# A change to a kernel

A Trainium2 kernel in raw Bass. Each change is traced through the code before it is run; then its result is given, and at the end why.

## The inputs

From the reference program:

~~~python
D_MODEL = 2048
BATCH = 1
SEQ = 512
DEPTH = 2
CHUNK = 64
EPS = 1e-6
NUM_BUCKETS = 32
MAX_DISTANCE = 1024
N_ATTN_HEADS = 16
A_HEADS = N_ATTN_HEADS
A_KV_HEADS = 4
A_HEAD_DIM = D_MODEL // 32
A_WIDTH = A_HEADS * A_HEAD_DIM
A_KV_WIDTH = A_KV_HEADS * A_HEAD_DIM
A_WINDOW = 128
B_HEADS = 4
B_QK_DIM = D_MODEL // 16
B_V_DIM = D_MODEL // 8
B_QK_WIDTH = B_HEADS * B_QK_DIM
B_V_WIDTH = B_HEADS * B_V_DIM
B_CONV = 4
C_HEADS = N_ATTN_HEADS
C_HEAD_DIM = D_MODEL // 16
C_WIDTH = C_HEADS * C_HEAD_DIM
C_LATENT = D_MODEL // 4
C_IDX_HEADS = 8
C_IDX_DIM = D_MODEL // 32
C_TOPK_MAX = 256
C_QUERY_BLOCK = 128
EVEN_WIDTHS = (A_WIDTH, A_KV_WIDTH, A_KV_WIDTH, A_WIDTH,
               B_QK_WIDTH, B_QK_WIDTH, B_V_WIDTH, B_HEADS, B_HEADS, B_V_WIDTH, B_V_WIDTH)
EVEN_IN = sum(EVEN_WIDTHS)
EVEN_OUT = A_WIDTH + B_V_WIDTH
ODD_WIDTHS = (C_WIDTH, C_LATENT, C_IDX_HEADS * C_IDX_DIM, C_IDX_DIM, C_IDX_HEADS, C_WIDTH)
ODD_IN = sum(ODD_WIDTHS)
def setup_inputs(seed: int = 0) -> dict:
    key = jax.random.key(seed)
    ks = jax.random.split(key, 24)
    ne = (DEPTH + 1) // 2
    no = DEPTH // 2
    f32 = jnp.float32
    def nrm(k, shape, scale):
        return jax.random.normal(k, shape, f32) * scale
    def gain(k, shape):
        return 1.0 + 0.02 * jax.random.normal(k, shape, f32)
    return {
        'x': nrm(ks[0], (BATCH, SEQ, D_MODEL), 1.0),
        'rel_bias': nrm(ks[1], (NUM_BUCKETS, N_ATTN_HEADS), 0.3),
        'norm_even': gain(ks[2], (ne, D_MODEL)),
        'w_in_even': nrm(ks[3], (ne, D_MODEL, EVEN_IN), D_MODEL ** -0.5),
        'a_q_norm': gain(ks[4], (ne, A_HEAD_DIM)),
        'a_k_norm': gain(ks[5], (ne, A_HEAD_DIM)),
        'a_sinks': nrm(ks[6], (ne, A_HEADS), 0.5),
        'b_conv_w': nrm(ks[7], (ne, B_CONV, 2 * B_QK_WIDTH), B_CONV ** -0.5),
        'b_conv_b': nrm(ks[8], (ne, 2 * B_QK_WIDTH), 0.02),
        'b_i_bias': nrm(ks[9], (ne, B_HEADS), 0.1),
        'b_f_bias': jnp.linspace(3.0, 6.0, B_HEADS, dtype=f32)[None, :] + nrm(ks[10], (ne, B_HEADS), 0.1),
        'b_out_norm': gain(ks[11], (ne, B_V_WIDTH)),
        'w_out_even': nrm(ks[12], (ne, EVEN_OUT, D_MODEL), EVEN_OUT ** -0.5),
        'norm_odd': gain(ks[13], (no, D_MODEL)),
        'w_in_odd': nrm(ks[14], (no, D_MODEL, ODD_IN), D_MODEL ** -0.5),
        'c_kv_norm': gain(ks[15], (no, C_LATENT)),
        'c_w_uk': nrm(ks[16], (no, C_LATENT, C_HEAD_DIM), C_LATENT ** -0.5),
        'c_w_uv': nrm(ks[17], (no, C_HEADS, C_LATENT, C_HEAD_DIM), C_LATENT ** -0.5),
        'c_q_norm': gain(ks[18], (no, C_HEAD_DIM)),
        'c_k_norm': gain(ks[19], (no, C_HEAD_DIM)),
        'w_out_odd': nrm(ks[20], (no, C_WIDTH, D_MODEL), C_WIDTH ** -0.5),
    }
def setup_inputs(seed=0):
    import zlib
    import numpy as np
    out = dict(_drawn_inputs(seed))
    spreads = {}
    factors = {'norm_even': 4.534,
     'a_q_norm': 8.0,
     'a_k_norm': 8.0,
     'a_sinks': 8.0,
     'b_conv_b': 8.0,
     'b_i_bias': 200.0,
     'b_out_norm': 7.924,
     'norm_odd': 4.739,
     'c_kv_norm': 8.0,
     'c_q_norm': 8.0,
     'c_k_norm': 8.0}
    for name, (base, spread) in spreads.items():
        noise = np.random.default_rng([zlib.crc32(name.encode()), seed]).standard_normal(out[name].shape)
        drawn = base * np.exp(spread * noise) if base else spread * noise
        out[name] = __import__('jax').numpy.asarray(drawn.astype(out[name].dtype))
    for name, factor in factors.items():
        out[name] = (out[name] * factor).astype(out[name].dtype)
    return out
~~~

## The kernel

This version passes the check below. Parts that the changes do not touch are left out, as marked.

~~~python
from contextlib import ExitStack
import numpy as np
import concourse.bass as bass
from concourse import mybir
F32 = mybir.dt.float32
F32R = mybir.dt.float32r
BF16 = mybir.dt.bfloat16
BYTES = {F32: 4, F32R: 4, BF16: 2}
ALU = mybir.AluOpType
ACT = mybir.ActivationFunctionType
AX = mybir.AxisListType.X
P = 128
D = 2048
T = 512
KT = D // P
# ... lines 16 to 21 stand in the diff
M_HEADS, M_QK, M_V = 4, 128, 256
C_HEADS, C_DIM, C_LAT, C_IH, C_ID, TOPK = 16, 128, 512, 8, 64, 128
LT = C_LAT // P
K0 = 0
GATES = 4
A0 = 5
M0 = A0 + 2 * A_PAIRS
E0 = M0 + 8 * M_HEADS
# ... lines 30 to 37 stand in the diff
def _cols(n):
    global NCOL
    NCOL += n
    return NCOL - n
G_EVEN = _cols(KT)
# ... lines 43 to 45 left out
G_LAT = _cols(LT)
G_CQ = _cols(1)
G_CK = _cols(1)
SINKS = _cols(8 * A_PAIRS)
# ... lines 50 to 54 left out
NBUCKET = 32
class Panel:
    def __init__(self, base, j=0, per=0):
        self.n = base + per * j
        self.slot = base % 2
        self.fills = base // 2 + (per // 2) * j + 1
        self.primed = not isinstance(self.n, int) or self.n >= 2
class OwnSteps:
    def __init__(self, eng, sem):
        self.eng, self.sem, self.base, self.k = eng, sem, 0, 0
    def mark(self, ins):
        ins.then_inc(self.sem, 1)
        self.k += 1
    def settle(self):
        self.eng.wait_ge(self.sem, self.base + self.k)
    def link(self, ins):
        self.mark(ins)
        self.settle()
    def enter(self, i, first, per):
        self.start = self.base + self.k
        self.base, self.k, self.per = self.start + (i - first) * per, 0, per
    def leave(self, count):
        assert self.k == self.per, (self.k, self.per)
        self.base, self.k = self.start + count * self.per, 0
# ... lines 79 to 96 left out
EVEN, ODD = Unit(True), Unit(False)
def trunk_program(nc, panels, xT, cols_in, const_src, onehot_in, rel_in, wuk_src, outT):
# ... lines 99 to 107 left out
    def zone(start):
        at = [start]
# ... lines 110 to 115 left out
        place.at = at
# ... lines 117 to 121 left out
    raw = [fixed(f"raw{i}", [P, KT, P]) for i in range(2)]
    wh = [fixed(f"wh{i}", [P, KT, P], F32R) for i in range(2)]
    wl = [fixed(f"wl{i}", [P, KT, P], F32R) for i in range(2)]
# ... lines 125 to 138 left out
    iwt = fixed("iwt", [P, TT, C_IH])
    v8 = fixed("v8", [P, 8])
    region = top[0]
# ... lines 142 to 184 left out
    zm.at[0] = early_end
# ... lines 186 to 199 left out
    q_c = zo("q_c", [P, T])
    zf_c = zo("zf_c", [P, T])
    s_o = zo.at[0]
    S_c = zo("S_c", [P, 1280])
    pt_o = zo.at[0]
# ... lines 205 to 207 left out
    sq_c = zo("sq_c", [P, T])
    mask_c = zo("mask_c", [P, 1280], BF16)
    th_c = os_c
    zq = zone(s_o)
    kfc = zq("kfc", [P, T])
    zq = zone(pt_o)
    ksqc = zq("ksqc", [P, T])
    krc = zq("krc", [P, T])
    zq = zone(region)
# ... lines 217 to 225 stand in the diff
    latf = zx("latf", [P, LT, T])
    sc = zx("sc", [P, 1152])
    wuk = zx("wuk", [P, LT, C_DIM])
    assert zx.at[0] <= xs_at + 4 * KT * T
    zt = zone(region)
# ... lines 231 to 235 left out
    SC_AT = {1: 0, 2: 256, 3: 640}
# ... lines 237 to 239 left out
    ones = const[:, ONES:ONES + P]
# ... lines 241 to 243 left out
    with ExitStack() as ctx:
        B = [ctx.enter_context(nc.psum_tensor(f"B{i}", [P, T], F32)) for i in range(8)]
        def sem(name):
            return ctx.enter_context(nc.semaphore(name))
        raw_in = [sem("raw_in0"), sem("raw_in1")]
        (hi_done, lo_done, mm_done, evac_done, h_hi, h_lo, const_in, tab_in, tab_mm, tab_sb, tab_out, toep_out,
         x_sq, x_ss, ss_mm, ss_rt, setup, identb_ok, rstd_ok) = map(sem, (
             "hi_done lo_done mm_done evac_done h_hi h_lo const_in tab_in tab_mm tab_sb tab_out toep_out "
             "x_sq x_ss ss_mm ss_rt setup identb_ok rstd_ok").split())
        x_in = [sem(f"x_in{i}") for i in range(4)]
        (ksq_ok, kss_mm, krt_ok, kd_ok, vT_mm, vA_ok, gate_f, gate_u, gate_a, acol_mm, acol_ok) = map(sem, (
            "ksq_ok kss_mm krt_ok kd_ok vT_mm vA_ok gate_f gate_u gate_a acol_mm acol_ok").split())
        (sq_ok, qss_mm, rtq_ok, lg_mm, bias_in, negm_ok, sk_ok, p_ok, pt_mm, pt_ok, pv_mm, os_ok, oT_mm, cat_ok,
         th_ok) = map(sem, ("sq_ok qss_mm rtq_ok lg_mm bias_in negm_ok sk_ok p_ok pt_mm pt_ok pv_mm os_ok oT_mm "
                            "cat_ok th_ok").split())
        (m_par, m_conv, m_cth, m_qk, m_bc, m_st, m_T, m_E, m_sel, m_P, m_vT, m_vA, m_gth, m_num, m_h, m_hsq, m_ss,
         m_rtk, m_cat, m_em) = map(sem, ("m_par m_conv m_cth m_qk m_bc m_st m_T m_E m_sel m_P m_vT m_vA m_gth m_num m_h "
                                   "m_hsq m_ss m_rtk m_cat m_em").split())
        res_in = [sem("res_in0"), sem("res_in1")]
        x1_out = sem("x1_out")
        y_out = [sem("y_out0"), sem("y_out1")]
        (iw_mm, iw_ok, isc_mm, rl_ok, rl_used, lsq_ok, lss_mm, lrt_ok, lat_ok, lath_ok, latl_ok, ck_mm, ckf_ok,
         cksq_ok, ckss_mm, ckrt_ok, kk_ok, mask_ok, x1_ss, wuk_in) = map(sem, (
             "iw_mm iw_ok isc_mm rl_ok rl_used lsq_ok lss_mm lrt_ok lat_ok lath_ok latl_ok ck_mm ckf_ok "
             "cksq_ok ckss_mm ckrt_ok kk_ok mask_ok x1_ss wuk_in").split())
        dve_own, act_own, pool_own = sem("dve_own"), sem("act_own"), sem("pool_own")
        def u_of(u, j):
            return j if u.even else A_PAIRS + j
        def pt_of(u, j):
            return 4 * j if u.even else 4 * A_PAIRS + ODD.banks * j
        block = ctx.enter_context(nc.Block())
        @block.sync
        def _(sp):
            def load(pn):
                if pn.primed:
                    sp.wait_ge(lo_done, pn.n - 1)
                sp.dma_start(raw[pn.slot][:, :, :].rearrange("p k c -> p (k c)"),
# ... lines 281 to 293 left out
        def _(pool):
# ... lines 295 to 306 left out
            for c in range(1, 4):
                pool.wait_ge(x_sq, c + 1)
                pool.tensor_tensor(ss4[:, :, :], ss4[:, :, :], sq4[:, :, :], ALU.add).then_inc(x_ss, 1)
# ... lines 310 to 322 left out
            with pool.Fori(1, M_HEADS + 1) as made:
                pool.wait_ge(cat_ok, A_PAIRS)
                pool.wait_ge(m_E, made)
                for s in range(TT):
                    blk = E[:, EOFF[s]:EOFF[s] + P]
                    last = pool.affine_select(out=blk, in_=blk, pattern=[[1, P]], compare_op=ALU.is_ge, fill=0.0,
                                              base=0, channel_multiplier=-1)
# ... lines 330 to 337 left out
            def even_out(i, last=False):
                for s in range(2):
                    m = 2 * i + s
                    pool.wait_ge(evac_done, E0 + m + 1)
                    pool.dma_start(x1T[bass.ds(m, 1), :, :].rearrange("a p n -> p (a n)"),
                                   xs[:, bass.ds(m, 1), :].rearrange("p a n -> p (a n)")).then_inc(x1_out, 16)
# ... lines 344 to 346 left out
                    own.link(pool.tensor_tensor(ptmp[:, :], tile, tile, ALU.mult))
                    add = pool.tensor_tensor(ssum[:, :], ssum[:, :], ptmp[:, :], ALU.add)
                    add.then_inc(x1_ss, 1) if last and s else own.link(add)
            with pool.Fori(0, KT // 2 - 1) as i:
# ... lines 351 to 353 left out
            even_out(KT // 2 - 1, last=True)
            pool.wait_ge(x1_out, 16 * KT)
            pool.wait_ge(h_lo, 3 * KT)
            pool.dma_start(wuk[:, :, :], wuk_src).then_inc(wuk_in, 16)
            def load_bias_c(h):
# ... lines 359 to 364 stand in the diff
            pool.wait_ge(pv_mm, A_PAIRS + C_HEADS)
            load_res(x1T, 0, 0)
            load_res(x1T, 1, 1)
            def odd_out(i, last=False):
                for s in range(2):
# ... lines 370 to 375 left out
            with pool.Fori(0, KT // 2 - 1) as i:
# ... lines 377 to 381 left out
        def _(pe):
            def mm(out, lhsT, rhs, start=True, stop=True):
                return nc.tensor.matmul(out, lhsT, rhs, start=start, stop=stop)
            def main_panel(pn, conv=None, between=None):
                pe.wait_ge(lo_done, pn.n + 1)
                if pn.primed:
                    pe.wait_ge(evac_done, pn.n - 1)
                acc, w1, w2 = B[pn.slot], wh[pn.slot], wl[pn.slot]
                for k in range(KT):
                    if between and k in between:
                        between[k]()
                    if conv is not None:
                        pe.wait_ge(h_lo, KT * conv + k + 1)
                    mm(acc[:, :], w1[:, k, :], hh[:, k, :], k == 0, False)
                    mm(acc[:, :], w1[:, k, :], hl[:, k, :], False, False)
                    last = mm(acc[:, :], w2[:, k, :], hh[:, k, :], False, k == KT - 1)
                last.then_inc(mm_done, 1)
# ... lines 399 to 403 left out
            def logits(u, j):
                q, sq, k = (None, sq_a, kd) if u.even else (q_c, sq_c, kk)
                pe.wait_ge(sq_ok, u_of(u, j) + 1)
# ... lines 407 to 411 left out
                for b, t, h, w, bank, c, _ in u.blocks:
                    dst = B[bank][:, c:c + w]
# ... lines 414 to 423 left out
            def transpose_weights(u, j):
                S = S_a if u.even else S_c
                pe.wait_ge(p_ok, u_of(u, j) + 1)
                n = len(u.pv)
                for i, (b, s, _) in enumerate(u.pv):
                    last = nc.tensor.transpose(B[2 + i // 4][:, (i % 4) * P:(i % 4 + 1) * P], S[:, s:s + P], ident)
                    if i % 4 == 3 or i == n - 1:
                        last.then_inc(pt_mm, 1)
            def weighted_values(u, j):
                PT, n = PT_a if u.even else PT_c, len(u.pv)
                for i, (b, _, vt) in enumerate(u.pv):
                    if i % 4 == 0:
                        pe.wait_ge(pt_ok, pt_of(u, j) + i // 4 + 1)
                    if u.even:
                        rhs = vA[:, vt, bass.ds((j // 2) * A_DIM, A_DIM)]
                    else:
                        rhs = V[:, vt, bass.ds(j * C_DIM, C_DIM)]
# ... lines 441 to 446 stand in the diff
            pe.wait_ge(const_in, 32)
            pe.wait_ge(tab_in, 32)
            mm(B[2][0:16, 0:512], rel_sb[:, :], once[:, 0:512])
            mm(B[3][0:16, 0:NREL - 512], rel_sb[:, :], once[:, 512:NREL]).then_inc(tab_mm, 1)
            def sum_squares():
                pe.wait_ge(x_ss, 3)
                for k in range(4):
                    last = mm(B[7][:, :], ones, ss4[:, k, :], k == 0, k == 3)
                last.then_inc(ss_mm, 1)
            main_panel(Panel(0), conv=0)
            main_panel(Panel(1), between={8: sum_squares})
            main_panel(Panel(2))
            for p in range(2):
                if p:
                    main_panel(Panel(3))
                pe.wait_ge(ksq_ok, p + 1)
                mm(B[2 + p][:, :], block1, ksq[p][:, :]).then_inc(kss_mm, 1)
            pe.wait_ge(evac_done, 3)
            transpose4(B[4], vf[0]).then_inc(vT_mm, 1)
            main_panel(Panel(4))
            pe.wait_ge(evac_done, 4)
            transpose4(B[5], vf[1]).then_inc(vT_mm, 1)
            def gate_columns():
                pe.wait_ge(gate_a, 1)
                for t in range(TT):
                    last = nc.tensor.transpose(B[7][:, 4 * t:4 * t + 4], ga[:, t * P:(t + 1) * P], ident[0:4, 0:4])
                last.then_inc(acol_mm, 1)
            main_panel(Panel(5))
            main_panel(Panel(6), between={8: gate_columns})
            pe.wait_ge(kd_ok, 2)
            pe.wait_ge(setup, 1)
            pe.wait_ge(identb_ok, 1)
# ... lines 479 to 500 stand in the diff
                    pe.wait_ge(gate_a, 2)
                mm(B[5][:, :], selcur[:, :], rows[:, 0, :])
                mm(B[6][:, :], selcur[:, :], rows[:, 1, :]).then_inc(m_bc, 1)
                pe.wait_ge(m_qk, 2 * h + 2)
                for s, (bank, c) in enumerate([(2, 0), (3, 0), (4, 0), (3, 384)]):
                    last = mm(B[bank][:, c:c + T - s * P], ks[:, s * P:(s + 1) * P], qs[:, s * P:T])
                last.then_inc(m_st, 1)
                main_panel(pn[3])
                if first:
                    pe.wait_ge(cat_ok, A_PAIRS)
                pe.wait_ge(evac_done, pn[2].n + 1)
                transpose4(B[7], mvf[0]).then_inc(m_vT, 1)
                main_panel(pn[4])
# ... lines 514 to 516 left out
                main_panel(pn[5])
# ... lines 518 to 534 left out
            with pe.Fori(1, M_HEADS) as h:
                head(h)
            main_panel(Panel(E0), conv=1)
            main_panel(Panel(E0 + 1))
            with pe.Fori(1, KT // 2) as i:
                main_panel(Panel(E0, i, 2))
                main_panel(Panel(E0 + 1, i, 2))
            main_panel(Panel(IKW), conv=2)
            pe.wait_ge(x1_ss, 1)
            mm(B[7][:, :], ones, ssum[:, :]).then_inc(ss_mm, 1)
            main_panel(Panel(IKW + 1))
            main_panel(Panel(IKW + 2))
            pe.wait_ge(evac_done, IKW + 1)
            pe.wait_ge(ss_rt, 2)
            for t in range(TT):
                last = nc.tensor.transpose(B[7][:, C_IH * t:C_IH * (t + 1)], iwf[:, t * P:(t + 1) * P],
                                           ident[0:C_IH, 0:C_IH])
            last.then_inc(iw_mm, 1)
# ... lines 553 to 579 stand in the diff
                if g == 0:
                    pe.wait_ge(latl_ok, LT)
                    pe.wait_ge(evac_done, U0)
                    pe.wait_ge(rl_ok, 3 * C_IH)
                if g >= 2:
                    pe.wait_ge(evac_done, pn.n - 1)
                w1 = wh[pn.slot][:, :, :].rearrange("p (c a) n -> p c (a n)", c=LT)
                w2 = wl[pn.slot][:, :, :].rearrange("p (c a) n -> p c (a n)", c=LT)
                for t in range(TT):
                    dst = B[4 * (g % 2) + t][:, :]
                    tok = slice(t * P, (t + 1) * P)
                    for c in range(LT):
                        mm(dst, lath[:, c, tok], w1[:, c, :], c == 0, False)
                        mm(dst, lath[:, c, tok], w2[:, c, :], False, False)
                        last = mm(dst, latl[:, c, tok], w1[:, c, :], False, c == LT - 1)
                last.then_inc(mm_done, 1)
            pe.wait_ge(wuk_in, 16)
            pe.wait_ge(evac_done, U0 + 3)
# ... lines 598 to 608 stand in the diff
            with pe.Fori(1, C_HEADS) as j:
                unit(ODD, O0, j)
            main_panel(Panel(F0), conv=3, between={
                13: lambda: transpose_weights(ODD, C_HEADS - 1),
                14: lambda: weighted_values(ODD, C_HEADS - 1),
                15: lambda: outputs(ODD, C_HEADS - 1)})
            main_panel(Panel(F0 + 1))
            with pe.Fori(1, KT // 2) as i:
                main_panel(Panel(F0, i, 2))
                main_panel(Panel(F0 + 1, i, 2))
        @block.scalar
        def _(act):
            own = OwnSteps(act, act_own)
            A = nc.scalar.activation
            def split_hi(pn):
                act.wait_ge(raw_in[pn.slot], 16 * pn.fills)
                if pn.primed:
                    act.wait_ge(mm_done, pn.n - 1)
                A(wh[pn.slot][:, :, :], raw[pn.slot][:, :, :], ACT.Copy).then_inc(hi_done, 1)
            def act_hi(k, gain=None):
                A(hh[:, k, :], xs[:, k, :], ACT.Copy, scale=col(gain + k) if gain is not None else 1.0)\
                    .then_inc(h_hi, 1)
# ... lines 631 to 636 stand in the diff
                    A(sq_a[0:64, :], qm[0:64, 0, :], ACT.Square)
# ... lines 638 to 645 stand in the diff
                    act.wait_ge(pt_mm, pt_of(u, j) + i + 1)
                    w = min(T, P * len(u.pv) - i * T)
                    A(PT[:, i * T:i * T + w], B[2 + i][:, 0:w], ACT.Copy).then_inc(pt_ok, 1)
            def after_z(u, j, last=False):
                base = (A0 if u.even else O0) + 1
# ... lines 651 to 654 left out
                if not last:
                    split_hi(Panel(base + 2, j, 2))
                else:
                    for k in range(KT - 1):
                        act.wait_ge(cat_ok, A_PAIRS + k + 1)
                        act_hi(k)
                act.wait_ge(evac_done, Panel(base, j, 2).n + 1)
# ... lines 662 to 672 left out
            for c in range(4):
# ... lines 674 to 678 left out
                A((sq4 if c else ss4)[:, :, :], xs[:, 4 * c:4 * c + 4, :], ACT.Square).then_inc(x_sq, 1)
# ... lines 680 to 688 left out
            for p in range(2):
                split_hi(Panel(2 + p))
                act.wait_ge(evac_done, p + 1)
                A(ksq[p][:, :], kf[p][:, :], ACT.Square).then_inc(ksq_ok, 1)
# ... lines 693 to 705 left out
            A(gu[:, :], gu[:, :], ACT.Ln, bias=ones[0:4, 0:1]).then_inc(gate_u, 1)
# ... lines 707 to 714 left out
            def head(h, first=False, last=False):
                pn = [Panel(M0 + u, h, 8) for u in range(10)]
                def ahead(u):
                    act.wait_ge(mm_done, pn[u].n + 1)
                    split_hi(pn[u + 2])
# ... lines 720 to 785 left out
            def ahead(n):
                act.wait_ge(mm_done, n + 1)
                split_hi(Panel(n + 2))
            act.wait_ge(ss_mm, 2)
            A(rt_tmp[:, :], B[7][:, :], ACT.Sqrt, bias=epsc[:, :], scale=1.0 / D).then_inc(ss_rt, 1)
            for n in range(IKW, IKW + 3):
                ahead(n)
            act.wait_ge(iw_mm, 1)
            A(iwt[:, :, :].rearrange("p t h -> p (t h)"), B[7][:, 0:TT * C_IH], ACT.Copy,
              scale=float(C_IH) ** -0.5).then_inc(iw_ok, 1)
            for n in range(IKW + 3, CKV):
                ahead(n)
            done = 0
            def relu_scores(t):
# ... lines 800 to 829 stand in the diff
            with act.Fori(1, C_HEADS - 1) as j:
                after_q(ODD, j)
                after_z(ODD, j)
            after_q(ODD, C_HEADS - 1)
            after_z(ODD, C_HEADS - 1, last=True)
            move_blocks(ODD, C_HEADS - 1)
            act.wait_ge(cat_ok, A_PAIRS + KT)
            act_hi(KT - 1)
            split_hi(Panel(F0 + 1))
            with act.Fori(0, KT // 2 - 1) as i:
# ... lines 840 to 843 left out
        def _(dve):
            own = OwnSteps(dve, dve_own)
            V_ = nc.vector
            def split_lo(pn):
                dve.wait_ge(hi_done, pn.n + 1)
                V_.tensor_tensor(wl[pn.slot][:, :, :], raw[pn.slot][:, :, :], wh[pn.slot][:, :, :].bitcast(F32),
                                 ALU.subtract).then_inc(lo_done, 1)
            def evac(pn, out, rows_=slice(0, P), out_rows=None):
                dve.wait_ge(mm_done, pn.n + 1)
                return V_.tensor_tensor(out, B[pn.slot][rows_, :], rstd[rows_, :], ALU.mult)
            def act_lo(k, phase, gain=None):
                dve.wait_ge(h_hi, KT * phase + k + 1)
                hi = hh[:, k, :].bitcast(F32)
                if gain is None:
                    ins = V_.tensor_tensor(hl[:, k, :], xs[:, k, :], hi, ALU.subtract)
                else:
                    ins = V_.scalar_tensor_tensor(hl[:, k, :], xs[:, k, :], col(gain + k), hi, ALU.mult, ALU.subtract)
                ins.then_inc(h_lo, 1)
            def after_q(u, j, first=False):
                base = A0 if u.even else O0
                pn = Panel(base, j, 2)
                if u.even:
                    evac(pn, qm[0:64, 0, :], slice(0, 64))
                    evac(pn, qm[64:128, 1, :], slice(64, 128)).then_inc(evac_done, 1)
                else:
                    evac(pn, q_c[:, :]).then_inc(evac_done, 1)
                split_lo(Panel(base + 2, j, 2))
                if not first:
                    normalise(u, j - 1)
            def normalise(u, j):
                n, OS = u.nb, os_a if u.even else os_c
                dve.wait_ge(p_ok, u_of(u, j) + 1)
                tot = sums
                if u.even:
                    own.link(V_.tensor_tensor(esink[:, 0:n], sums[:, 0:n], esink[:, 0:n], ALU.add))
                    tot = esink
                own.link(V_.reciprocal(rinv[:, 0:n], tot[:, 0:n]))
                dve.wait_ge(pv_mm, u_of(u, j) + 1)
                V_.tensor_tensor(OS[:, :].rearrange("p (b d) -> p b d", b=n),
                                 B[6][:, :].rearrange("p (b d) -> p b d", b=n),
                                 rinv[:, 0:n].unsqueeze(2).to_broadcast([P, n, u.ow]), ALU.mult).then_inc(os_ok, 1)
            def gate_out(u, j):
                dve.wait_ge(oT_mm, u_of(u, j) + 1)
                V_.scalar_tensor_tensor(xs[:, bass.ds(j, 1), :].rearrange("p a n -> p (a n)"), B[7][:, :], 0.5,
                                        (sz_a if u.even else zf_c)[:, :], ALU.mult, ALU.mult).then_inc(cat_ok, 1)
            def after_z(u, j, first=False, last=False):
                base = (A0 if u.even else O0) + 1
# ... lines 891 to 897 left out
                evac(Panel(base, j, 2), zf[:, :]).then_inc(evac_done, 1)
# ... lines 899 to 909 left out
                if u.even:
# ... lines 911 to 915 left out
                    V_.tensor_tensor(sink_arg[:, :], negm[:, :], ns, ALU.subtract).then_inc(sk_ok, 1)
# ... lines 917 to 940 left out
            for p in range(2):
                evac(Panel(p), kf[p][:, :]).then_inc(evac_done, 1)
                split_lo(Panel(2 + p))
            for p in range(2):
                evac(Panel(2 + p), vf[p][:, :]).then_inc(evac_done, 1)
# ... lines 946 to 957 left out
            evac(Panel(GATES), gf[:, :], slice(32, 36)).then_inc(evac_done, 1)
# ... lines 959 to 962 left out
            V_.tensor_scalar(gf[:, :], gf[:, :], cols[0:4, F_BIAS:F_BIAS + 1], None, ALU.add).then_inc(gate_f, 1)
# ... lines 964 to 967 left out
            V_.tensor_tensor(ga[:, :], gi[:, :], gb[:, :], ALU.subtract).then_inc(gate_a, 1)
            dve.wait_ge(gate_a, 1)
            own.link(V_.tensor_tensor_scan(rows[:, 0, :], ga[:, :], ga[:, :], 0.0, ALU.max, ALU.max))
            V_.tensor_tensor(rows[:, 1, :], gb[:, :], rows[:, 0, :], ALU.add).then_inc(gate_a, 1)
            after_q(EVEN, 0, first=True)
            dve.wait_ge(acol_mm, 1)
            after_z(EVEN, 0, first=True)
            with dve.Fori(1, A_PAIRS) as j:
                own.enter(j, 1, EVEN_STEPS)
                after_q(EVEN, j)
                after_z(EVEN, j)
            own.leave(A_PAIRS - 1)
            def head(h, first=False, last=False):
                pn = [Panel(M0 + u, h, 8) for u in range(10)]
                if first:
                    dve.wait_ge(acol_ok, 1)
                own.mark(V_.tensor_copy(hp[:, :], cols[:, bass.ds(M_PAR + 12 * h, 12)]))
                own.mark(V_.tensor_copy(acur[:, :], acol[:, bass.ds(TT * h, TT)]))
                V_.tensor_copy(selcur[:, :], const[0:4, bass.ds(SEL + P * h, P)]).then_inc(m_par, 1)
                if first:
                    own.mark(V_.memset(cx[:, 0:3], 0.0))
                own.settle()
# ... lines 990 to 997 stand in the diff
                    for tap in range(3):
                        ins = V_.scalar_tensor_tensor(cy[:, :], cx[:, tap:tap + T], hp[:, 4 * u + tap:4 * u + tap + 1],
                                                      cy[:, :], ALU.mult, ALU.add)
# ... lines 1001 to 1006 stand in the diff
                for s in range(TT):
                    ins = V_.tensor_scalar(Tm[:, EOFF[s]:EOFF[s] + T - s * P], B[5][:, s * P:T], acur[:, s:s + 1], 0.0,
                                           ALU.subtract, ALU.max)
                ins.then_inc(m_T, 1)
                evac(pn[3], mvf[1][:, :]).then_inc(evac_done, 1)
                split_lo(pn[5])
                dve.wait_ge(m_st, h + 1)
                dve.wait_ge(m_sel, h + 1)
                for s, (bank, c) in enumerate([(2, 0), (3, 0), (4, 0), (3, 384)]):
                    w = T - s * P
                    e = E[:, EOFF[s]:EOFF[s] + w]
                    ins = V_.scalar_tensor_tensor(e, B[bank][:, c:c + w], 0.25 * float(M_QK) ** -0.5, e,
                                                  ALU.mult, ALU.mult)
                ins.then_inc(m_P, 1)
                for v in range(2):
                    if v:
                        dve.wait_ge(m_gth, 4 * h + 1)
                    evac(pn[4 + v], ogf[:, :]).then_inc(evac_done, 1)
# ... lines 1025 to 1030 left out
                for w in range(2):
                    ins = V_.tensor_tensor(hn[w][:, :], B[2 + w][:, :], dd[:, :], ALU.mult)
                    own.mark(ins) if w == 0 else ins.then_inc(m_h, 1)
                for v in range(2):
                    if v == 0:
                        dve.wait_ge(m_gth, 4 * h + 2)
                    evac(pn[6 + v], ogf[:, :]).then_inc(evac_done, 1)
# ... lines 1038 to 1052 left out
                    V_.scalar_tensor_tensor(xs[:, bass.ds(A_PAIRS + 2 * h + v, 1), :].rearrange("p a n -> p (a n)"),
                                            hn[v][:, :], 0.25, G[v][:, :], ALU.mult, ALU.mult).then_inc(m_cat, 1)
# ... lines 1055 to 1063 left out
            def even_out(i, last=False):
                for s in range(2):
# ... lines 1066 to 1068 left out
                    V_.tensor_tensor(xs[:, bass.ds(2 * i + s, 1), :].rearrange("p a n -> p (a n)"), B[pn.slot][:, :],
                                     res[s][:, :], ALU.add).then_inc(evac_done, 1)
                    if not (last and s):
                        split_lo(Panel(E0 + 2 + s, i, 2))
            with dve.Fori(0, KT // 2 - 1) as i:
# ... lines 1074 to 1077 left out
            split_lo(Panel(IKW + 1))
            dve.wait_ge(ss_rt, 2)
            V_.reciprocal(rstd[:, :], rt_tmp[:, :]).then_inc(rstd_ok, 1)
            dve.wait_ge(rstd_ok, 1)
            own.mark(evac(Panel(IKW), ik[0:64, :], slice(0, 64)))
            own.mark(evac(Panel(IKW), ik[64:128, :], slice(0, 64)))
            evac(Panel(IKW), iwf[:, :], slice(64, 72)).then_inc(evac_done, 1)
            split_lo(Panel(IKW + 2))
# ... lines 1086 to 1119 stand in the diff
                return V_.tensor_scalar(mask_c[:, c:c + w], sc[:, at:at + w], TAKEN * 0.9, NEG, ALU.is_gt, ALU.mult)
            for c in range(LT):
                if c == 0:
# ... lines 1123 to 1133 stand in the diff
                V_.scalar_tensor_tensor(latf[:, c, :], latf[:, c, :], col(G_LAT + c), latr[:, :], ALU.mult, ALU.mult)\
                    .then_inc(lat_ok, 1)
            for c in range(LT):
# ... lines 1137 to 1158 stand in the diff
                .then_inc(kk_ok, 1)
            after_z(ODD, 0, first=True)
            with dve.Fori(1, C_HEADS - 1) as j:
                own.enter(j, 1, ODD_STEPS)
                after_q(ODD, j)
                after_z(ODD, j)
            own.leave(C_HEADS - 2)
            after_q(ODD, C_HEADS - 1)
            after_z(ODD, C_HEADS - 1, last=True)
            for k in range(6, KT - 1):
                act_lo(k, 3)
            normalise(ODD, C_HEADS - 1)
            gate_out(ODD, C_HEADS - 1)
            act_lo(KT - 1, 3)
            split_lo(Panel(F0 + 1))
            def odd_out(i, last=False):
                for s in range(2):
# ... lines 1176 to 1180 left out
                    V_.tensor_tensor(yt[s][:, :], B[pn.slot][:, :], res[s][:, :], ALU.add).then_inc(evac_done, 1)
# ... lines 1182 to 1190 left out
def buckets():
    rel = np.arange(NREL) - (T - 1)
    half, exact = NBUCKET // 2, NBUCKET // 4
# ... lines 1194 to 1197 left out
def kernel(**inputs):
# ... lines 1199 to 1202 left out
    def columns(w, c, n=P):
        return w[:, c:c + n].reshape(KT, P, n).transpose(1, 0, 2)
    we, wo = a["w_in_even"][0], a["w_in_odd"][0]
    panels = np.zeros((NPANEL, P, KT * P), f32)
    def put(n, block):
        panels[n].reshape(P, KT, P)[:, :, :block.shape[2]] = block
    for i in range(4):
        put(K0 + i, columns(we, 1024 + P * i))
    put(GATES, columns(we, 4608, 4))
    panels[GATES].reshape(P, KT, P)[:, :, 32:36] = columns(we, 4612, 4)
    for j in range(A_PAIRS):
        put(A0 + 2 * j, columns(we, P * j))
        put(A0 + 2 * j + 1, columns(we, 1536 + P * j))
    for h in range(M_HEADS):
        for u, c in enumerate([2560 + P * h, 3072 + P * h, 3584 + 256 * h, 3712 + 256 * h, 4616 + 256 * h,
                               4744 + 256 * h, 5640 + 256 * h, 5768 + 256 * h]):
            put(M0 + 8 * h + u, columns(we, c))
    iq_c = 2048 + 512
    ik_c = iq_c + C_IH * C_ID
    cz_c = ik_c + C_ID + C_IH
    put(IKW, columns(wo, ik_c, C_ID + C_IH))
    for i in range(4):
        put(IQ0 + i, columns(wo, iq_c + P * i))
        put(CKV + i, columns(wo, 2048 + P * i))
# ... lines 1227 to 1233 stand in the diff
        put(F0 + m, columns(a["w_out_odd"][0], P * m))
    cols = np.zeros((P, NCOL), f32)
    cols[:, G_EVEN:G_EVEN + KT] = a["norm_even"][0].reshape(KT, P).T
    cols[:, G_ODD:G_ODD + KT] = a["norm_odd"][0].reshape(KT, P).T
    cols[:, G_AQ] = np.concatenate([a["a_q_norm"][0]] * 2)
    cols[:, G_AK] = np.concatenate([a["a_k_norm"][0]] * 2)
    cols[:, G_LAT:G_LAT + LT] = a["c_kv_norm"][0].reshape(LT, P).T
    cols[:, G_CQ] = a["c_q_norm"][0]
    cols[:, G_CK] = a["c_k_norm"][0]
    sinks = np.broadcast_to(a["a_sinks"][0].reshape(A_PAIRS, 1, 2), (A_PAIRS, TT, 2))
    cols[:, SINKS:SINKS + 8 * A_PAIRS] = sinks.reshape(1, -1)
# ... lines 1245 to 1279 left out
~~~

## The check

Each version is built for the chip and then run in the instruction-level simulator with its race detector on. The run must end, and the outputs must be finite and agree with the reference within bounds. A version can fail by a data race, a semaphore race, a deadlock, NaN or inf, wrong values, a read of memory that it has not written, or a refusal by the build. The simulator fills memory that was never written with NaN and refuses most reads of bytes that still belong to an earlier tile.

## Change 1, to the kernel above

~~~diff
--- before.py
+++ after.py
@@ -16,6 +16,7 @@
 TT = T // P
 EPS = 1e-6
 NEG = -1e30
+UNROLL = 4
 TAKEN = -3e38
 FUTURE = -1e38
 A_DIM, A_PAIRS, A_KV = 64, 8, 4
@@ -30,8 +31,9 @@
 IKW = E0 + KT
 IQ0 = IKW + 1
 CKV = IQ0 + 4
-U0 = CKV + LT
-O0 = U0 + 4
+Q0 = CKV + LT
+U0 = Q0 + 1
+O0 = U0 + 3
 F0 = O0 + 2 * C_HEADS
 NPANEL = F0 + KT
 NCOL = 0
@@ -217,9 +219,10 @@
     iq = zq("iq", [P, TT, T])
     ik = zq("ik", [P, T])
     iwf = zq("iwf", [C_IH, T])
-    rl = [zq(f"rl{i}", [P, T]) for i in range(2)]
+    rl = [zq(f"rl{i}", [P, T]) for i in range(4)]
     latsq = zq("latsq", [P, LT, T])
     latr = zq("latr", [P, T])
+    assert zq.at[0] <= region + 4 * TT * C_HEADS * C_DIM
     zx = zone(xs_at)
     lath = zx("lath", [P, LT, T], F32R)
     latl = zx("latl", [P, LT, T], F32R)
@@ -359,6 +362,26 @@
                 pool.dma_start(bias_c[:, 0, :], toep_d[bass.ds(h, 1), :, :].rearrange("a p n -> p (a n)"))\
                     .then_inc(bias_in, 16)
             load_bias_c(0)
+            pool.wait_ge(iw_ok, 1)
+            done = 0
+            for t in range(1, TT):
+                w, at = P * (t + 1), SC_AT[t]
+                dst = sc[:, at:at + w]
+                for h in range(C_IH):
+                    pool.wait_ge(rl_ok, done + 1)
+                    src = rl[done % 4][:, 0:w]
+                    if h == 0:
+                        pool.tensor_scalar(dst, src, iwt[:, t, h:h + 1], None, ALU.mult).then_inc(rl_used, 1)
+                    else:
+                        pool.scalar_tensor_tensor(dst, src, iwt[:, t, h:h + 1], dst, ALU.mult, ALU.add)\
+                            .then_inc(rl_used, 1)
+                    done += 1
+                    pool.wait_ge(rl_used, done)
+            pool.wait_ge(lo_done, U0)
+            for n in range(U0, O0 + 3):
+                pool.wait_ge(hi_done, n + 1)
+                pool.tensor_tensor(wl[n % 2][:, :, :], raw[n % 2][:, :, :], wh[n % 2][:, :, :].bitcast(F32),
+                                   ALU.subtract).then_inc(lo_done, 1)
             with pool.Fori(1, C_HEADS) as h:
                 pool.wait_ge(negm_ok, A_PAIRS + h)
                 load_bias_c(h)
@@ -441,6 +464,9 @@
                     last = mm(B[6][:, b * u.ow:(b + 1) * u.ow], PT[:, i * P:(i + 1) * P], rhs,
                               i == 0 or u.pv[i - 1][0] != b, i == n - 1 or u.pv[i + 1][0] != b)
                 last.then_inc(pv_mm, 1)
+            def rest_of_unit(u, j):
+                return {0: lambda: transpose_weights(u, j), 6: lambda: weighted_values(u, j),
+                        12: lambda: outputs(u, j)}
             def outputs(u, j):
                 pe.wait_ge(os_ok, u_of(u, j) + 1)
                 transpose4(B[7], os_a if u.even else os_c).then_inc(oT_mm, 1)
@@ -479,22 +505,16 @@
             pe.wait_ge(vA_ok, 2)
             logits(EVEN, 0)
             def unit(u, base, j):
-                main_panel(Panel(base, j, 2), between={13: lambda: transpose_weights(u, j - 1)})
-                weighted_values(u, j - 1)
-                main_panel(Panel(base + 1, j, 2), between={7: lambda: outputs(u, j - 1)})
+                main_panel(Panel(base, j, 2))
+                main_panel(Panel(base + 1, j, 2), between=rest_of_unit(u, j - 1))
                 logits(u, j)
             pe.wait_ge(acol_ok, 1)
             with pe.Fori(1, A_PAIRS) as j:
                 unit(EVEN, A0, j)
             def head(h, first=False):
                 pn = [Panel(M0 + u, h, 8) for u in range(8)]
-                if first:
-                    main_panel(pn[0], between={13: lambda: transpose_weights(EVEN, A_PAIRS - 1)})
-                    weighted_values(EVEN, A_PAIRS - 1)
-                    main_panel(pn[1], between={7: lambda: outputs(EVEN, A_PAIRS - 1)})
-                else:
-                    main_panel(pn[0])
-                    main_panel(pn[1])
+                main_panel(pn[0])
+                main_panel(pn[1], between=rest_of_unit(EVEN, A_PAIRS - 1) if first else None)
                 main_panel(pn[2])
                 pe.wait_ge(m_par, h + 1)
                 if first:
@@ -553,27 +573,25 @@
             main_panel(Panel(IKW + 3))
             main_panel(Panel(IKW + 4))
             done = 0
-            def index_scores(t):
+            def index_scores(t, half):
                 nonlocal done
                 pe.wait_ge(evac_done, IQ0 + 4)
                 w = P * (t + 1)
-                for h in range(C_IH):
+                for h in range(4 * half, 4 * half + 4):
                     if done >= 4:
                         pe.wait_ge(rl_ok, done - 3)
                     r = slice(64 * (h % 2), 64 * (h % 2) + 64)
                     mm(B[2 + done % 4][:, 0:w], iq[r, h // 2, t * P:(t + 1) * P], ik[r, 0:w]).then_inc(isc_mm, 1)
                     done += 1
-            main_panel(Panel(CKV))
-            index_scores(1)
-            main_panel(Panel(CKV + 1))
-            index_scores(2)
-            main_panel(Panel(CKV + 2))
-            index_scores(3)
+            for c in range(3):
+                main_panel(Panel(CKV + c), between={5: lambda: index_scores(c + 1, 0),
+                                                    11: lambda: index_scores(c + 1, 1)})
             main_panel(Panel(CKV + 3))
             pe.wait_ge(lsq_ok, LT)
             for c in range(LT):
                 last = mm(B[6][:, :], ones, latsq[:, c, :], c == 0, c == LT - 1)
             last.then_inc(lss_mm, 1)
+            main_panel(Panel(Q0))
             for g in range(4):
                 pn = Panel(U0 + g)
                 pe.wait_ge(lo_done, pn.n + 1)
@@ -598,11 +616,11 @@
             for c in range(LT):
                 last = mm(B[2][:, :], wuk[:, c, :], latf[:, c, :], c == 0, c == LT - 1)
             last.then_inc(ck_mm, 1)
-            main_panel(Panel(O0))
-            pe.wait_ge(cksq_ok, 1)
-            mm(B[3][:, :], ones, ksqc[:, :]).then_inc(ckss_mm, 1)
-            main_panel(Panel(O0 + 1))
-            pe.wait_ge(evac_done, O0)
+            def key_squares():
+                pe.wait_ge(cksq_ok, 1)
+                mm(B[3][:, :], ones, ksqc[:, :]).then_inc(ckss_mm, 1)
+            main_panel(Panel(O0 + 1), between={6: key_squares})
+            pe.wait_ge(evac_done, O0 + 1)
             pe.wait_ge(kk_ok, 1)
             pe.wait_ge(mask_ok, 1)
             logits(ODD, 0)
@@ -631,6 +649,8 @@
             def after_q(u, j, first=False, lookahead=True):
                 pn = Panel(A0 if u.even else O0, j, 2)
                 act.wait_ge(mm_done, pn.n + 1)
+                if not first:
+                    move_blocks(u, j - 1)
                 split_hi(Panel((A0 if u.even else O0) + 2, j, 2))
                 act.wait_ge(evac_done, pn.n + 1)
                 if u.even:
@@ -638,8 +658,6 @@
                     A(sq_a[64:128, :], qm[64:128, 1, :], ACT.Square).then_inc(sq_ok, 1)
                 else:
                     A(sq_c[:, :], q_c[:, :], ACT.Square).then_inc(sq_ok, 1)
-                if not first:
-                    move_blocks(u, j - 1)
             def move_blocks(u, j):
                 PT = PT_a if u.even else PT_c
                 for i in range(u.banks):
@@ -800,30 +818,35 @@
                 nonlocal done
                 for h in range(C_IH):
                     act.wait_ge(isc_mm, done + 1)
-                    if done >= 2:
-                        act.wait_ge(rl_used, done - 1)
-                    A(rl[done % 2][:, 0:P * (t + 1)], B[2 + done % 4][:, 0:P * (t + 1)], ACT.Relu,
+                    if done >= 4:
+                        act.wait_ge(rl_used, done - 3)
+                    A(rl[done % 4][:, 0:P * (t + 1)], B[2 + done % 4][:, 0:P * (t + 1)], ACT.Relu,
                       scale=float(C_ID) ** -0.5).then_inc(rl_ok, 1)
                     done += 1
+            relu_scores(1)
             for c in range(LT):
                 ahead(CKV + c)
                 act.wait_ge(evac_done, CKV + c + 1)
                 A(latsq[:, c, :], latf[:, c, :], ACT.Square).then_inc(lsq_ok, 1)
-                if c < 3:
-                    relu_scores(c + 1)
+                if c < 2:
+                    relu_scores(c + 2)
             act.wait_ge(lss_mm, 1)
             A(latr[:, :], B[6][:, :], ACT.Sqrt, bias=epsc[:, :], scale=1.0 / C_LAT).then_inc(lrt_ok, 1)
             for c in range(LT):
                 act.wait_ge(lat_ok, c + 1)
                 A(lath[:, c, :], latf[:, c, :], ACT.Copy).then_inc(lath_ok, 1)
+            ahead(Q0)
+            act.wait_ge(evac_done, Q0 + 1)
+            A(sq_c[:, :], q_c[:, :], ACT.Square).then_inc(sq_ok, 1)
             for g in range(4):
                 ahead(U0 + g)
+                if g == 0:
+                    act.wait_ge(rl_used, 3 * C_IH)
                 for t in range(TT):
                     ins = A(V[:, t, g * T:(g + 1) * T], B[4 * (g % 2) + t][:, :], ACT.Copy)
                 ins.then_inc(evac_done, 1)
             act.wait_ge(ckf_ok, 1)
             A(ksqc[:, :], kfc[:, :], ACT.Square).then_inc(cksq_ok, 1)
-            after_q(ODD, 0, first=True)
             act.wait_ge(ckss_mm, 1)
             A(krc[:, :], B[3][:, :], ACT.Sqrt, bias=epsc[:, :], scale=1.0 / C_DIM).then_inc(ckrt_ok, 1)
             after_z(ODD, 0)
@@ -990,8 +1013,8 @@
                 for u, dst in ((0, qs), (1, ks)):
                     evac(pn[u], cx[:, 3:3 + T]).then_inc(evac_done, 1)
                     split_lo(pn[u + 2])
-                    if first:
-                        normalise(EVEN, A_PAIRS - 1) if u == 0 else gate_out(EVEN, A_PAIRS - 1)
+                    if first and u == 1:
+                        gate_out(EVEN, A_PAIRS - 1)
                     dve.wait_ge(evac_done, pn[u].n + 1)
                     own.link(V_.tensor_scalar(cy[:, :], cx[:, 3:3 + T], hp[:, 4 * u + 3:4 * u + 4],
                                               hp[:, 8 + u:9 + u], ALU.mult, ALU.add))
@@ -1001,6 +1024,8 @@
                         own.link(ins) if tap < 2 else ins.then_inc(m_conv, 1)
                     dve.wait_ge(m_cth, 2 * h + u + 1)
                     V_.scalar_tensor_tensor(dst[:, :], cth[:, :], 1.0, cy[:, :], ALU.add, ALU.mult).then_inc(m_qk, 1)
+                    if first and u == 0:
+                        normalise(EVEN, A_PAIRS - 1)
                 evac(pn[2], mvf[0][:, :]).then_inc(evac_done, 1)
                 split_lo(pn[4])
                 dve.wait_ge(m_bc, h + 1)
@@ -1086,34 +1111,23 @@
             for p in range(4):
                 evac(Panel(IQ0 + p), iq[:, p, :]).then_inc(evac_done, 1)
                 split_lo(Panel(IQ0 + p + 2))
-            dve.wait_ge(iw_ok, 1)
-            done = 0
-            def add_scores(t):
-                nonlocal done
-                w, at = P * (t + 1), SC_AT[t]
-                dst = sc[:, at:at + w]
-                for h in range(C_IH):
-                    dve.wait_ge(rl_ok, done + 1)
-                    src = rl[done % 2][:, 0:w]
-                    if h == 0:
-                        V_.tensor_scalar(dst, src, iwt[:, t, h:h + 1], None, ALU.mult).then_inc(rl_used, 1)
-                    else:
-                        V_.scalar_tensor_tensor(dst, src, iwt[:, t, h:h + 1], dst, ALU.mult, ALU.add)\
-                            .then_inc(rl_used, 1)
-                    done += 1
-                    dve.wait_ge(rl_used, done)
-                own.link(V_.memset(sc[0:64, at + w - 64:at + w], FUTURE))
             def take(t, rounds):
                 w, at = P * (t + 1), SC_AT[t]
                 dst = sc[:, at:at + w]
+                own.settle()
                 first = own.base + own.k + 1
-                with dve.Fori(first, first + 2 * rounds, 2) as found:
-                    V_.max(v8[:, :], dst).then_inc(dve_own, 1)
-                    dve.wait_ge(rl_used, C_IH * t)
-                    dve.wait_ge(dve_own, found)
-                    V_.match_replace(dst, v8[:, :], dst, TAKEN).then_inc(dve_own, 1)
-                    dve.wait_ge(dve_own, found + 1)
+                with dve.Fori(first, first + 2 * rounds, 2 * UNROLL) as found:
+                    for r in range(UNROLL):
+                        V_.max(v8[:, :], dst).then_inc(dve_own, 1)
+                        dve.wait_ge(rl_used, C_IH * t)
+                        dve.wait_ge(dve_own, found + 2 * r if r else found)
+                        V_.match_replace(dst, v8[:, :], dst, TAKEN).then_inc(dve_own, 1)
+                        dve.wait_ge(dve_own, found + 2 * r + 1)
                 own.k += 2 * rounds
+            def hide_future(t):
+                end = SC_AT[t] + P * (t + 1)
+                dve.wait_ge(rl_used, C_IH * t)
+                own.link(V_.memset(sc[0:64, end - 64:end], FUTURE))
             def make_mask(t):
                 w, at = P * (t + 1), SC_AT[t]
                 c = ODD.blocks[t][6]
@@ -1123,11 +1137,13 @@
                     dve.wait_ge(x1_out, 16 * KT)
                     dve.wait_ge(h_lo, 3 * KT)
                 evac(Panel(CKV + c), latf[:, c, :]).then_inc(evac_done, 1)
-                split_lo(Panel(CKV + c + 2))
                 if c < 3:
-                    add_scores(c + 1)
-                for t, r in [[], [(1, 10)], [(1, 6)], [(2, 6)]][c]:
-                    take(t, r)
+                    split_lo(Panel(CKV + c + 2))
+                if c in (0, 2):
+                    hide_future(1 + c // 2)
+                if c < 3:
+                    take(1 + c // 2, 8)
+            take(2, 4)
             dve.wait_ge(lrt_ok, 1)
             own.link(V_.reciprocal(latr[:, :], latr[:, :]))
             for c in range(LT):
@@ -1137,22 +1153,20 @@
                 dve.wait_ge(lath_ok, c + 1)
                 V_.tensor_tensor(latl[:, c, :], latf[:, c, :], lath[:, c, :].bitcast(F32), ALU.subtract)\
                     .then_inc(latl_ok, 1)
-            rounds = [[(2, 10)], [(3, 6)], [(3, 6)], [(3, 4)]]
-            for g in range(4):
-                for t, r in rounds[g]:
-                    take(t, r)
-                split_lo(Panel(U0 + g + 2))
-                if g == 3:
-                    dve.wait_ge(ck_mm, 1)
-                    V_.tensor_copy(kfc[:, :], B[2][:, :]).then_inc(ckf_ok, 1)
-            dve.wait_ge(evac_done, O0)
+            evac(Panel(Q0), q_c[:, :]).then_inc(evac_done, 1)
+            take(2, 4)
+            hide_future(3)
+            take(3, 16)
+            dve.wait_ge(ck_mm, 1)
+            V_.tensor_copy(kfc[:, :], B[2][:, :]).then_inc(ckf_ok, 1)
+            dve.wait_ge(evac_done, O0 + 1)
+            dve.wait_ge(lo_done, O0 + 3)
             own.mark(V_.memset(mask_c[:, 0:P], 0.0))
             own.settle()
             own.mark(V_.memset(mask_c[0:64, 64:128], NEG))
             for t in range(1, TT):
                 ins = make_mask(t)
                 own.mark(ins) if t < TT - 1 else ins.then_inc(mask_ok, 1)
-            after_q(ODD, 0, first=True)
             dve.wait_ge(ckrt_ok, 1)
             own.link(V_.reciprocal(krc[:, :], krc[:, :]))
             V_.scalar_tensor_tensor(kk[:, :], kfc[:, :], kgain[:, 1:2], krc[:, :], ALU.mult, ALU.mult)\
@@ -1227,7 +1241,7 @@
         uv = a["c_w_uv"][0][4 * i:4 * i + 4].reshape(4, LT, P, C_DIM)
         panels[U0 + i] = uv.transpose(2, 1, 0, 3).reshape(P, KT * P)
     for h in range(C_HEADS):
-        put(O0 + 2 * h, columns(wo, P * h))
+        put(O0 + 2 * h if h else Q0, columns(wo, P * h))
         put(O0 + 2 * h + 1, columns(wo, cz_c + P * h))
     for m in range(KT):
         put(E0 + m, columns(a["w_out_even"][0], P * m))
~~~

### Trace

1. Hunks in order. `UNROLL = 4`. Panel constants: `Q0` inserted, `U0 = Q0 + 1`, `O0 = U0 + 3`. `rl` grows from two buffers to four, with an assert on `zq`. Pool gains the score accumulation into `sc` (`rl_ok`, `rl_used`) and the splits of panels `U0` to `O0 + 2` (`hi_done`, `lo_done`). PE moves a unit's transposes, values and outputs into the second panel, interleaves `index_scores`, adds panel `Q0`, and moves `key_squares`. ACT puts `move_blocks` before `split_hi`, uses four `rl` slots, and squares `q_c` early. DVE moves `normalise` in head 0, unrolls `take`, adds `hide_future`, and drops scores, late splits and `after_q(ODD, 0)`. The host puts head 0's q columns at `Q0`.

2. Numbers. M0 = 21, E0 = 53, IKW = 69, IQ0 = 70, CKV = 74, Q0 = 78, U0 = 79, O0 = 82, F0 = 114. Index 82 is both U0+3 and O0. Does the host write it twice? `put(O0 + 2 * h if h else Q0, ...)` sends h=0 to 78, so 82 holds only the fourth value panel. Head 0's z is 83 and head 1's q is 84. The total stays 130.

3. High splits. The CKV loop's `ahead(74..77)` makes 76..79, `ahead(Q0)` makes 80, `ahead(79..82)` makes 81..84, and `after_z(ODD, 0)` makes 85. None is missing after the removal of `after_q(ODD, 0)`.

4. Low splits. DVE reaches 78 with `if c < 3`, giving a count of 79. Pool starts after `pool.wait_ge(lo_done, U0)`, which is 79, and makes 79..84, reaching 85. DVE then has `dve.wait_ge(lo_done, O0 + 3)`, 85, before its next split. Can two engines' increments meet one wait? The two handovers forbid it. Raw and `wh` are ready by `hi_done`; old `wl` readers are finished because `split_hi` waited `mm_done`. SP reloads `raw` only after the corresponding `lo_done`.

5. Evacuation counts. DVE evacuates 78, count 79. PE's g=0 waits `evac_done, U0`, also 79, so ACT's increments 80..83 follow. DVE waits `evac_done, O0 + 1`, 83, before its z evacuation. The order is total.

6. PSUM. Value groups use B0-3, B4-7, B0-3, B4-7. At g=0, B0 is free by count 79 and B2-5 by `rl_ok` 24. B6's Sqrt precedes `latl_ok`, and B7's `iwt` read precedes the relus on ACT. For g=2 the wait is 80, for g=3 it is 81. `ck` into B2 waits `evac_done, U0 + 3`, 82, so group 2 is out of B0-3. `key_squares` writes B3 under the same guarantee while B1 accumulates. Logits wait 83, so B4-7 are free, and `kk_ok` puts B3's Sqrt behind them.

7. Score pipeline. At done=4 ACT waits `rl_used` 1 and reuses slot 0; at done=23 it waits 20 and reuses slot 3, last used by 19. PE waits `rl_ok` 1 before returning to B2. Pool reads after `rl_ok` done+1, and waits on its own completion each time. The Trainium skill's page "GPSIMD Engine Reference" says Pool instructions are not a barrier between cores; the semaphore wait meets that warning. `iwt` is covered by `iw_ok`.

8. Is `sc` still `xs` when Pool first writes it? Earlier on Pool stand `x1_out, 16 * KT` and `h_lo, 3 * KT`, so the stores and both splits of `xs` have finished. Pool's operands are all SBUF, none PSUM. The Trainium skill does not say whether `scalar_tensor_tensor` is refused on Pool; nothing printed rules it out.

9. Space of `zq`: iq 8192, ik 2048, iwf 2048, rl 8192, latsq 8192, latr 2048, together 30720 bytes; the assert allows 32768, so it holds. If V starts at region, group 0 and t=2 overwrites bytes 16384..18431, which are `rl[2]`. Pool may still be reading it there. `act.wait_ge(rl_used, 3 * C_IH)` precedes the first V write and closes this. The `latsq` reads are covered by `lss_mm`, and `latr` by ACT's four `lat_ok` waits. V's placement is in left-out lines.

10. Liveness around CKV. `relu_scores(1)` precedes `ahead(74)`. Its matmuls are inside panel 74, whose high split came from `ahead(72)`, so no cycle arises. Score 2 is inside panel 75, split by `ahead(73)`; score 3 is inside 76, split by `ahead(74)`. Pool waits only for relus. DVE's `hide_future(1)` comes after `split_lo(76)`. The lambdas over `c` are called within their own trip.

11. `take`. Let found=f. Increments give f, f+1, f+2, f+3, up to f+7; waits are `found`, f+1, f+2, f+3 and so on. The step 8 matches eight increments. Rounds 8, 4 and 16 give 2, 1 and 4 trips. Totals are 8+8, 8+4+4 and 16, each 16 rounds or 128 keys. `hide_future` precedes the first take of each t and waits `rl_used` 8t, so Pool's final write is ordered before the memset.

12. Early q. `q_c` is written after `mm_done` 79, and ACT squares it after `evac_done` 79, giving `sq_ok` 9, what logits for unit 8 needs. `kfc` lies at S_c; `ksqc` and `krc` start at PT_c. If PT_c has ten 128-column blocks it is 5120 bytes against their 4096, leaving `sq_c` untouched. The exact placements are left out. `hh` still holds phase 2 for panel 78.

13. The unit reorder, j=1 odd. Panel 84 runs, then 85 needs `lo_done` 86, from the previous `after_z`. At k=0 the transposes wait `p_ok` 9. ACT waits `mm_done` 85, then `pt_mm`, which PE gives at the start of panel 85. Values at k=6 need `pt_ok`, so no cycle with ACT. Outputs at k=12 need `os_ok`; DVE gets there after `split_lo(86)`, whose high split follows `move_blocks`, and after `pv_mm` from k=6. A middle trip repeats this; the last trip uses the unchanged F0 hooks. PT reuse is safe because `pt_mm` follows the previous values in PE order, and the skill's "TensorE: Matmul & The Clock Gate" states that matmuls complete in program order.

14. Head 0. PE's panel 22 needs only splits made before. ACT's `move_blocks` for the last pair is in left-out lines, but the old code needed it before panel 22, so it cannot await that panel's completion. DVE now finishes conv u=0 before `normalise(EVEN, 7)`. Could `cy`, `cth` or `qs` overlay PT_a, S_a or vA, whose readers were previously finished by `pv_mm`? The zone lines around `zm.at[0] = early_end` are left out, so this stays open. B6 is safe: `m_bc` is behind `outputs`, hence `os_ok`. `gate_out` remains after the second evacuation, and B7 reuse waits `cat_ok`.

15. Key path. DVE copies `kfc`, ACT squares, PE sums at k=6 of panel 83, ACT takes the root, DVE makes `kk`. DVE's mask wait for `lo_done` 85 needs ACT's `ahead(82)`, which precedes `ckf_ok`. There is no cycle.

16. Weighing. No printed line yields a fault. The riskiest new access is ACT's V write over Pool's `rl`, closed by `act.wait_ge(rl_used, 3 * C_IH)`. Remaining doubts are the hidden overlays in head 0 and Pool's fused operation. The forecast is a pass.

Verdict before the run: it passes the check (chance of passing: 75 in 100).

### Result

The version was refused by the build.

~~~text
ValueError: I-351: Engine Pool is invalid for TensorScalarPtr instruction. Must be DVE. A scalar_tensor_tensor runs only on the Vector engine (DVE), and the compiler refuses the program. Use nc.vector.scalar_tensor_tensor
  line 1289, in kernel: trunk_program(nc, t["panels"], t["xT"], t["cols_in"], t["const_src"], t["onehot_in"], t["rel_in"], t["wuk_src"],
  line 296, in trunk_program: @block.gpsimd
  line 376, in _: pool.scalar_tensor_tensor(dst, src, iwt[:, t, h:h + 1], dst, ALU.mult, ALU.add)\
~~~

## Trying a fix

The message refuses `pool.scalar_tensor_tensor` at line 376: that operation belongs to DVE. Change 1 moved the score sum from DVE to Pool and carried over the fused multiply and add. Step 8 asked about exactly this operation and then let it pass. The `h == 0` line, a `pool.tensor_scalar`, was traced before it without a refusal, so the first refusal comes at `h == 1`. A repair must form the product and the sum with operations that Pool takes, keep one `rl_used` increment per score, and put a completion wait or an explicit drain between the two. Returning the sum to DVE would undo the change. The product can overwrite its own `rl` slot, which ACT refills only after `rl_used`. No other printed Pool line uses the fused form.

~~~diff
--- before.py
+++ after.py
@@ -374,6 +374,6 @@
                         pool.tensor_scalar(dst, src, iwt[:, t, h:h + 1], None, ALU.mult).then_inc(rl_used, 1)
                     else:
-                        pool.scalar_tensor_tensor(dst, src, iwt[:, t, h:h + 1], dst, ALU.mult, ALU.add)\
-                            .then_inc(rl_used, 1)
+                        own.link(pool.tensor_scalar(src, src, iwt[:, t, h:h + 1], None, ALU.mult))
+                        pool.tensor_tensor(dst, dst, src, ALU.add).then_inc(rl_used, 1)
                     done += 1
                     pool.wait_ge(rl_used, done)
~~~

Pool now multiplies in place, waits through `own.link`, and adds. `rl_used` still rises once per score, after both instructions, so ACT's slot waits and the final 24 hold. No space is added; `pool_own` gains 21 increments outside any loop. The risks are a left-out line on Pool's `own`, a later refusal of `tensor_scalar` with a per-partition scalar on Pool, and the hidden overlays of head 0, which no run has yet tested. A pass is more likely than not. Chance of passing: 77 in 100.

The patched version passed the check.

The pass confirms that the build takes `pool.tensor_scalar` with the `iwt` column, also in place, and `pool.tensor_tensor` on `sc`; the patched version was not run on a chip. The patch cures the fault. It gives up the single fused instruction: 21 scores now take two and a wait between them. The rest of change 1 stays, and no run tested its hunks alone. No other printed Pool line needs mending.

## Why change 1 failed

The rule comes from the build's message: the fused multiply and add belongs to the Vector engine alone. It is a rule about the operation and its engine, so no semaphore value or order of events can satisfy it. The per-partition scalar is not what is refused, since the passing version keeps it on Pool. Before the change the same call stood on `V_`, and that engine protected it.

On a chip. The build refuses this version, so no program exists and nothing reaches a chip.

The trace in hindsight. Step 8 reached the exact call and passed it with "nothing printed rules it out", so the absence of a rule was used to go on. Step 16 kept "Pool's fused operation" only as a remaining doubt, while the forecast stayed a pass. Its sentence "No printed line yields a fault" is false: the printed Pool line is the one the build refused. The ACT write over `rl` that it ranked as riskiest had no part in the result.

The printed code gave reason to weigh the doubt more. Every `scalar_tensor_tensor` printed from the earlier kernel is on `V_`. Its printed Pool compute calls are `tensor_tensor` and `affine_select`. The diff's fused Pool call was the first of its kind, carried over from the removed DVE loop with the engine changed. That does not prove the refusal, but a legality fault of this kind, an operation on the wrong engine, is met at build, ahead of every ordering question that the trace studied.

The recounts hold: panels 78, 79 and 82, `rl_used` 1 and 20 at done 4 and 23, 30720 bytes against 32768, and 16 rounds for each t. The refused version never ran the orderings they support. The patched version ran them, and the check found no fault, also in the head 0 overlays that step 14 left open.

To carry over. When a loop moves from the Vector engine to Pool, check each operation in it for legality on Pool, the fused `scalar_tensor_tensor` above all. A printed Pool `tensor_tensor` does not vouch for it.
